# A change to a kernel

A Trainium2 kernel in raw Bass. Each change is traced through the code before it is run; then its result is given, and at the end why.

## The inputs

From the reference program:

~~~python
D_MODEL = 1024
BATCH = 1
SEQ = 256
DEPTH = 1
CHUNK = 64
N_META = 16
BLOCK = math.gcd(N_META, CHUNK)
N_MIXERS = 2
N_LAYERS_A = (DEPTH + N_MIXERS - 1) // N_MIXERS
N_LAYERS_B = DEPTH // N_MIXERS
EPS = 1e-6
D_FF = 2816
A_HEADS = 8
A_DK = D_MODEL // 2 // A_HEADS
A_DV = D_MODEL // A_HEADS
A_CONV = 4
A_QK = A_HEADS * A_DK
A_V = A_HEADS * A_DV
A_COLS = 2 * A_QK + 2 * A_V + 2 * A_HEADS
B_HEADS = 8
B_DK = 128
B_DV = D_MODEL // B_HEADS
B_F = B_HEADS * B_DK
B_I = B_HEADS * B_DV
B_COLS = 2 * B_F + 2 * B_I
DEPTH_2 = 2
HEAD_DIM = 64
N_ATT_HEADS = 8
ATT_WIDTH = N_ATT_HEADS * HEAD_DIM
N_CONV_GROUPS = 8
CONV_WIDTH = 512
MIX_WIDTH = ATT_WIDTH + CONV_WIDTH
IN_COLS = 4 * ATT_WIDTH + 4 * CONV_WIDTH
CONV_K = 3
DILATED_CONFIGS = ((128, 1), (512, 4), (2048, 16))
NUM_BUCKETS = 32
MAX_DISTANCE = 1024
Q_BLOCK = 128
_drawn_inputs = setup_inputs
def setup_inputs(seed=0):
    out = dict(first_inputs(seed))
    for name, value in second_inputs(seed + 1).items():
        if name != "x":
            out[name + "_2"] = value
    return out
def setup_inputs(seed=0):
    import zlib
    import numpy as np
    out = dict(_drawn_inputs(seed))
    spreads = {}
    factors = {'a_conv_b': 3.932, 'rel_bias_2': 3.425, 'post_norm_g_2': 4.11}
    for name, (base, spread) in spreads.items():
        noise = np.random.default_rng([zlib.crc32(name.encode()), seed]).standard_normal(out[name].shape)
        drawn = base * np.exp(spread * noise) if base else spread * noise
        out[name] = __import__('jax').numpy.asarray(drawn.astype(out[name].dtype))
    for name, factor in factors.items():
        out[name] = (out[name] * factor).astype(out[name].dtype)
    return out
~~~

## The kernel

This version passes the check below. Parts that the changes do not touch are left out, as marked.

~~~python
from contextlib import ExitStack
from functools import partial
import numpy as np
import concourse.bass as bass
from concourse import mybir
F32 = mybir.dt.float32
F32R = mybir.dt.float32r
ALU = mybir.AluOpType
ACT = mybir.ActivationFunctionType
AX_X = mybir.AxisListType.X
P = 128
D = 1024
KT = D // P
S = 256
NMETA = 16
T = S + NMETA
DFF = 2816
NF = DFF // P
NH = 8
EPS = 1e-6
NEG = -1.0e30
CH = 1024
NB_FFN = 2 * NF + NF
NB_A = 25 + 8
NB_L = 40
NCHUNK = 2 * NB_FFN + NB_A + 2 * NB_L
NADA = 48
V_NG = 0
V_CW = V_NG + 48
V_CB = V_CW + 32
V_BADA = V_CB + 8
V_PRE = V_BADA + 48
V_POST = V_PRE + 16
V_CW2 = V_POST + 16
V_C = V_CW2 + 24
V_GB = V_C + 8
NVEC = V_GB + 2
C_ID = 0
C_ONE = C_ID + 128
C_MASK = C_ONE + 128
C_EH = C_MASK + 272
C_SEL = C_EH + 64
NCONST = C_SEL + 1024
def bucket_of(rel):
    n = np.abs(rel)
    nf = np.maximum(n, 1).astype(np.float32)
    large = 8 + (np.log(nf / np.float32(8)) / np.float32(np.log(1024 / 8)) * np.float32(8)).astype(np.int32)
    large = np.minimum(large, 15)
    return np.where(rel > 0, 16, 0) + np.where(n < 8, n, large)
# ... lines 50 to 62 left out
    mult = (np.abs(rel) <= 64).astype(np.float64) + (rel % 4 == 0) + (rel % 16 == 0)
# ... lines 64 to 66 left out
class Eng:
    def __init__(self, sem):
        self.sem, self.n, self.ops, self.seen = sem, 0, [], {}
    def wait(self, *marks):
        for m in marks:
            if m is not None and self.seen.get(id(m[0]), 0) < m[1]:
                self.seen[id(m[0])] = m[1]
                self.ops.append((None, m))
    def __call__(self, fn, *after):
        self.wait(*after)
        self.n += 1
        self.ops.append((fn, (self.sem, 1)))
        return (self.sem, self.n)
    def quiet(self, fn, *after):
        self.wait(*after)
        self.ops.append((fn, None))
    def dma(self, fn, mark, *after):
        self.wait(*after)
        self.ops.append((fn, (mark[0], 16)))
        return mark
    def replay(self, eng):
        for fn, m in self.ops:
            if fn is None:
                eng.wait_ge(m[0], m[1])
            elif m is None:
                fn()
            else:
                fn().then_inc(m[0], m[1])
def build(nc, xT, wst, wada, vec, cst, tab, rb, outT):
    ctx = ExitStack()
    with ctx:
        def sb(name, shape, dt=F32, c=ctx):
            return c.enter_context(nc.sbuf_tensor(name, shape, dt))
        def sem(name):
            return ctx.enter_context(nc.semaphore(name))
        NRAW, NW, NADR = 5, 5, 3
        raw = sb("raw", [P, NRAW, CH])
        w1 = sb("w1", [P, NW, CH], F32R)
        w2 = sb("w2", [P, NW, CH], F32R)
        hT = sb("hT", [P, KT, T])
        u1 = sb("u1", [P, KT, T], F32R)
        u2 = sb("u2", [P, KT, T], F32R)
        yg = sb("yg", [P, KT, T])
        sq = sb("sq", [P, 4, T])
        sqa = sb("sqa", [P, 3, T])
        sqg = sb("sqg", [P, 2, T])
        hyg = sb("hyg", [P, 2, T])
        wts = sb("wts", [P, 12])
        sums = sb("sums", [P, 12])
        msh = sb("msh", [P, 4])
        rst2 = sb("rst2", [P, 4])
        tmp = sb("tmp", [P, 4, T])
        vc = sb("vc", [P, NVEC])
        cs = sb("cs", [P, NCONST])
        gh = sb("gh", [P, 24])
        cact = sb("cact", [P, KT])
        mod = sb("mod", [P, 48])
        G2 = sb("G2", [P, 2, KT])
        GP2 = sb("GP2", [P, 2, KT])
        sst = sb("sst", [P, 4])
        rst = sb("rst", [P, 4])
        eps3 = sb("eps3", [P, 4])
        Bt = sb("Bt", [P, NH, 384])
        ps = ctx.enter_context(nc.psum_tensor("ps", [P, 8, 512], F32))
        se = {k: sem("s_" + k) for k in ("pe", "act", "dve", "pool")}
        pe, act, dve, pool = (Eng(se[k]) for k in ("pe", "act", "dve", "pool"))
        sp = Eng(None)
# ... lines 134 to 140 left out
        drt = nc.dram_tensor("bias_rows", [NH, 512], F32)
        m_vec = sp.dma(partial(nc.sync.dma_start, vc[:, :], vec), (s_in[2], 16))
        m_x = []
# ... lines 144 to 150 left out
        def load():
            c = st["load"]
            st["load"] += 1
            m = (s_raw[c % NRAW], 16 * (c // NRAW + 1))
            landed[c] = sp.dma(partial(nc.sync.dma_start, raw[:, c % NRAW, :], wst[c]), m, freed.get(c - NRAW))
        def advance(upto):
            while st["split"] <= min(upto, NCHUNK - 1):
                c = st["split"]
                st["split"] += 1
                while st["load"] < min(c + NRAW, NCHUNK):
                    load()
                r, a, b = raw[:, c % NRAW, :], w1[:, c % NW, :], w2[:, c % NW, :]
                m = act(partial(nc.scalar.copy, a, r), landed[c], used.get(c - NW))
                split[c] = freed[c] = dve(partial(nc.vector.tensor_tensor, b, r, a.bitcast(F32), ALU.subtract),
                                          m, landed[c], used.get(c - NW))
        def chunk(ahead=True):
            c = st["use"]
            st["use"] += 1
            if ahead:
                advance(c + NW - 1)
            pe.wait(split[c])
            return c
        def done_chunk(c, mark):
            used[c] = mark
        free = {b: None for b in range(8)}
        rot = [0]
        def take():
            b = rot[0] % 4
            rot[0] += 1
            return b
        def tile_products(out, c, kt, x1, x2, first, last, mark):
            o = (kt % 8) * P
            a, b = w1[:, c % NW, o:o + P], w2[:, c % NW, o:o + P]
            pe.quiet(partial(nc.tensor.matmul, out, a, x1, start=first, stop=False))
            pe.quiet(partial(nc.tensor.matmul, out, a, x2, start=False, stop=False))
            f = partial(nc.tensor.matmul, out, b, x1, start=False, stop=last)
            return pe(f) if mark else pe.quiet(f)
        HB = 3
        ready = []
        def head(x1, x2, n, high, low, order=range(KT), hook=None, nb=HB):
            c_ = [chunk(i == 0) for i in range(nb)]
            b_ = [take() for _ in range(nb)]
            pe.wait(*[free[b] for b in b_])
            if high is um1:
                warm(5)
            for i, kt in enumerate(order):
                if hook:
                    hook(i)
                o = kt * P
                pe.wait(high[kt])
                for b, c in zip(b_, c_):
                    for w in (w1, w2):
                        pe.quiet(partial(nc.tensor.matmul, ps[:, b, 0:n], w[:, c % NW, o:o + P], x1[:, kt, :],
                                         start=i == 0 and w is w1, stop=False))
                pe.wait(low[kt])
                for b, c in zip(b_, c_):
                    f = partial(nc.tensor.matmul, ps[:, b, 0:n], w1[:, c % NW, o:o + P], x2[:, kt, :], start=False,
                                stop=i == KT - 1)
                    if i < KT - 1:
                        pe.quiet(f)
                    else:
                        m = pe(f)
                        done_chunk(c, m)
                        ready.append((b, m))
        def block(x1, x2, n, mid=None):
            if ready:
                return ready.pop(0)
            b = take()
            c = chunk()
            pe.wait(free[b])
            for kt in range(KT):
                if mid and kt == KT - 2:
                    mid()
                m = tile_products(ps[:, b, 0:n], c, kt, x1[:, kt, :], x2[:, kt, :], kt == 0, kt == KT - 1,
                                  kt == KT - 1)
            done_chunk(c, m)
            return b, m
        def row_of_tiles(n_out, n_k, x1, x2, n, evac, after, paired=True):
            t = 0
            c = None
            if n_k == KT:
                head(x1, x2, n, *after)
                for j in range(n_out):
                    evac(j, *block(x1, x2, n, partial(early_sums, n, paired) if j == n_out - 1 else None))
                return
            for j in range(n_out):
                b = take()
                pe.wait(free[b])
                for kt in range(n_k):
                    if j == n_out - 1 and kt == n_k // 2:
                        early_sums(n, paired)
                    pe.wait(after[kt] if j == 0 else None)
                    if t % 8 == 0:
                        c = chunk()
                    end = t % 8 == 7 or kt == n_k - 1
                    m = tile_products(ps[:, b, 0:n], c, t, x1[:, kt, :], x2[:, kt, :], kt == 0, kt == n_k - 1, end)
                    if t % 8 == 7:
                        done_chunk(c, m)
                    t += 1
                evac(j, b, m)
        ad = {"load": 0, "use": 0}
        sb_acc, sb_adr = {}, []
        ada_used, ada_land, acc_m = {}, {}, {}
        def ada_load():
            k = ad["load"]
            ad["load"] += 1
            adr = sb_adr[k // 24]
            ada_land[k] = sp.dma(partial(nc.sync.dma_start, adr[:, k % NADR, :], wada[k]),
                                 (s_ada[k % NADR], 16 * (k // NADR + 1)), ada_used.get(k - NADR))
        def ada_step(acc, guard=None):
            k = ad["use"]
            ad["use"] += 1
            kt, third = (k % 24) // 3, k % 3
            a, w, c = acc[:, 1024 * third:1024 * third + 1024], sb_adr[k // 24][:, k % NADR, :], cact[:, kt:kt + 1]
            if kt == 0:
                m = dve(partial(nc.vector.tensor_scalar, a, w, c, None, ALU.mult), ada_land[k], m_cact, guard)
            else:
                m = dve(partial(nc.vector.scalar_tensor_tensor, a, w, c, a, ALU.mult, ALU.add), ada_land[k],
                        acc_m[third])
            ada_used[k] = acc_m[third] = m
            if ad["load"] % 24:
                ada_load()
        def ada_sums(l, acc):
            b = 4
            for n in range(24):
                ad_q.append((l, n, b, partial(nc.tensor.matmul, ps[:, b, 256 + n:257 + n], acc[:, 128 * n:128 * n + 128],
                                              ones[:, 0:1], start=True, stop=True)))
        def warm(count):
            pe.wait(free[4], m_cst)
            for _ in range(count):
                pe.quiet(partial(nc.tensor.matmul, ps[:, 4, 0:128], ones, ones, start=True, stop=True))
        def fill(count):
            for _ in range(min(count, len(ad_q))):
                l, n, b, f = ad_q.pop(0)
                if n == 0:
                    pe.wait(free[b], *acc_m.values())
                if n < 23:
                    pe.quiet(f)
                else:
                    ad["done"] = (l, b, pe(f))
        def ada_bias():
            if "done" in ad:
                l, b, m = ad.pop("done")
                free[b] = mod_m[l] = dve(partial(nc.vector.tensor_tensor, mod[:, 24 * l:24 * l + 24], ps[:, b, 256:280],
                                                 vc[:, V_BADA + 24 * l:V_BADA + 24 * l + 24], ALU.add), m, m_vec)
        ad_q = []
        mod_m = {}
        sqr, sgr, hyr = [None] * 4, [None] * 2, [None] * 2
        state = {"sqi": 0}
        def tok_tiles(n):
            return [(0, 128), (128, 256)] + ([(256, 272)] if n == T else [])
        def sum_tiles(n):
            return [(16, 144), (144, 272), (0, 16)] if n == T else [(0, 128), (128, 256)]
        SUM_Y, SUM_G, SUM_C = (0, 2, 4), (1, 3, 5), (0, 1, 2)
        def column_sums(bank, src, n, w, cols, first, last, *after):
            pe.wait(*after, free[bank] if first else None)
            tt = sum_tiles(n)
            nw = w[1] - w[0]
            for j, (a, e) in enumerate(tt):
                f = partial(nc.tensor.matmul, ps[0:e - a, bank, cols[j]:cols[j] + nw], src[:, a:e],
                            wts[:, w[0]:w[1]], start=(first and j == 0), stop=last, skip_group_check=True)
                m = pe(f) if j == len(tt) - 1 else pe.quiet(f)
            return m
        W_ONE, W_TWO = (0, 1), (1, 2)
        def evac_tile(src, n, off, k, gain, gw, after, paired):
            i, i2 = state["sqi"] % 4, state["sqi"] % 2
            state["sqi"] += 1
            h, y = hT[:, k, off:off + n], yg[:, k, 0:n]
            to_yg = partial(nc.scalar.mul, y, src, gain)
            if k == 0:
                state["ya"] = act(partial(nc.scalar.activation, sqa[:, 0, 0:n], src, ACT.Square), after,
                                  state.get("early"))
                if paired:
                    state["ga"] = act(partial(nc.scalar.activation, sqa[:, 1, 0:n], src, ACT.Square, scale=gain))
                my = act(to_yg, after)
                if paired:
                    state["ca"] = dve(partial(nc.vector.tensor_tensor, sqa[:, 2, 0:n], y, h, ALU.mult), my,
                                      state.get("early"))
            elif k < KT - 1:
                q = act(partial(nc.scalar.activation, sq[:, i, 0:n], src, ACT.Square), after, sqr[i])
                sqr[i] = state["ya"] = pool(partial(nc.gpsimd.tensor_tensor, sqa[:, 0, 0:n], sqa[:, 0, 0:n],
                                                    sq[:, i, 0:n], ALU.add), q, state["ya"])
                if paired:
                    q = act(partial(nc.scalar.activation, sqg[:, i2, 0:n], src, ACT.Square, scale=gain), sgr[i2])
                    sgr[i2] = state["ga"] = pool(partial(nc.gpsimd.tensor_tensor, sqa[:, 1, 0:n], sqa[:, 1, 0:n],
                                                         sqg[:, i2, 0:n], ALU.add), q, state["ga"])
                my = act(to_yg, after)
                if paired:
                    c = dve(partial(nc.vector.tensor_tensor, hyg[:, i2, 0:n], y, h, ALU.mult), my, hyr[i2])
                    hyr[i2] = state["ca"] = dve(partial(nc.vector.tensor_tensor, sqa[:, 2, 0:n], sqa[:, 2, 0:n],
                                                        hyg[:, i2, 0:n], ALU.add), c, state["ca"])
            else:
                q = act(partial(nc.scalar.activation, sq[:, i, 0:n], src, ACT.Square), after, sqr[i])
                if ad_q:
                    fill(2)
                else:
                    warm(2)
                c = None
                if paired:
                    sqr[i] = column_sums(7, sq[:, i, :], n, gw, SUM_Y, False, True, q)
                    c = dve(partial(nc.vector.scalar_tensor_tensor, hyg[:, i2, 0:n], src, gain, h, ALU.mult,
                                    ALU.mult), q, hyr[i2])
                    hyr[i2] = state["sum_c"] = column_sums(5, hyg[:, i2, :], n, W_TWO, SUM_C, False, True, c)
                else:
                    sqr[i] = column_sums(7, sq[:, i, :], n, W_ONE, SUM_Y, False, True, q)
                state["sum"] = sqr[i]
                my = act(to_yg, after, c)
            return my
        def early_sums(n, paired):
            m = column_sums(7, sqa[:, 0, :], n, W_ONE, SUM_Y, True, False, state["ya"])
            if paired:
                column_sums(7, sqa[:, 1, :], n, W_ONE, SUM_G, False, False, state["ga"])
                m = column_sums(5, sqa[:, 2, :], n, W_TWO, SUM_C, True, False, state["ca"])
            state["early"] = m
        def spread(bank, n, col, m):
            for j, (a, e) in enumerate(sum_tiles(n)):
                mm = pe(partial(nc.tensor.matmul, ps[:, bank, a:e], col[0:e - a, j:j + 1].broadcast_to([e - a, P]),
                                cs[0:e - a, C_ID:C_ID + e - a], start=True, stop=True), m, free[bank])
            return mm
        def rms_broadcast(n):
            tt = sum_tiles(n)
            nt = len(tt)
            m = dve(partial(nc.vector.tensor_scalar, sst[:, 0:2], ps[:, 7, 0:4:2], EPS, None, ALU.add),
                    state["sum"], state.get("pow"))
            if nt == 3:
                m = dve(partial(nc.vector.tensor_scalar, sst[0:16, 2:3], ps[0:16, 7, 4:5], EPS, None, ALU.add))
            free[7] = m
            m = state["pow"] = pool(partial(nc.gpsimd.tensor_tensor, rst[:, 0:nt], sst[:, 0:nt], eps3[:, 0:nt],
                                            ALU.pow), m, m_eps, state.get("bc"))
            if ad_q:
                fill(2)
            else:
                warm(3)
            state["bc"] = spread(6, n, rst, m)
            ada_bias()
            return state["bc"]
        def rms_pair(n):
            nt = len(sum_tiles(n))
            m = dve(partial(nc.vector.tensor_scalar, sst[:, 0:2], ps[:, 7, 0:4:2], EPS, None, ALU.add),
                    state["sum"], state.get("pow"))
            if nt == 3:
                m = dve(partial(nc.vector.tensor_scalar, sst[0:16, 2:3], ps[0:16, 7, 4:5], EPS, None, ALU.add))
            m1 = state["pow"] = pool(partial(nc.gpsimd.tensor_tensor, rst[:, 0:nt], sst[:, 0:nt], eps3[:, 0:nt],
                                             ALU.pow), m, m_eps, state.get("bc"))
            mc = dve(partial(nc.vector.tensor_copy, sums[:, 0:4], ps[:, 7, 0:4]))
            if nt == 3:
                mc = dve(partial(nc.vector.tensor_copy, sums[0:16, 4:6], ps[0:16, 7, 4:6]))
            free[7] = mc
            mc = dve(partial(nc.vector.tensor_copy, sums[:, 6:8], ps[:, 5, 0:2]), state["sum_c"])
            if nt == 3:
                mc = dve(partial(nc.vector.tensor_copy, sums[0:16, 8:9], ps[0:16, 5, 2:3]))
            free[5] = mc
            if ad_q:
                fill(4)
            else:
                warm(4)
            r1 = spread(6, n, rst, m1)
            rows = [P, P, 16]
            dve.wait(mc, m1)
            for j in range(nt):
                p = rows[j]
                g, c = SUM_G[j], 6 + SUM_C[j]
                mt = dve(partial(nc.vector.scalar_tensor_tensor, sst[0:p, j:j + 1], sums[0:p, g:g + 1],
                                 rst[0:p, j:j + 1], sums[0:p, c:c + 1], ALU.mult, ALU.add))
            dve.wait(mt)
            for j in range(nt):
                p = rows[j]
                mt = dve(partial(nc.vector.scalar_tensor_tensor, msh[0:p, j:j + 1], sst[0:p, j:j + 1],
                                 rst[0:p, j:j + 1], msh[0:p, j:j + 1], ALU.mult, ALU.add), state.get("pow2"))
            mt = dve(partial(nc.vector.tensor_scalar, msh[:, 0:nt], msh[:, 0:nt], EPS, None, ALU.max), mt)
            m2 = state["pow2"] = pool(partial(nc.gpsimd.tensor_tensor, rst2[:, 0:nt], msh[:, 0:nt], eps3[:, 0:nt],
                                              ALU.pow), mt, state.get("bc2"))
            if ad_q:
                fill(3)
            else:
                warm(3)
            r2 = spread(5, n, rst2, m2)
            ada_bias()
            state["bc"], state["bc2"] = r1, r2
            return r1, r2
        tmpr = [None] * 4
        ustate = {"use": None}
        um, um1 = {}, {}
        def normalise(n, off, gain, shift, r_mark, h_marks, extra=None, step=None, bank=6):
            out = []
            for k in range(KT):
                i = k % 4
                if step:
                    step(k)
                m = dve(partial(nc.vector.scalar_tensor_tensor,
                    tmp[:, i, 0:n], hT[:, k, off:off + n], gain(k), ps[:, bank, 0:n], ALU.mult, ALU.mult),
                    r_mark, h_marks[k], tmpr[i], extra)
                last = m
                if shift is None:
                    a = act(partial(nc.scalar.copy, u1[:, k, 0:n], tmp[:, i, 0:n]), m, ustate["use"])
                    out.append((k, i, a, None))
                else:
                    a = act(partial(nc.scalar.activation, u1[:, k, 0:n], tmp[:, i, 0:n], ACT.Identity,
                                                                  bias=shift(k)), m, ustate["use"])
                    out.append((k, i, a, shift(k)))
                um1[k] = a
                if k >= 1:
                    low(out, n)
            free[bank] = last
            low(out, n)
            return None
        def add_and_normalise(n, off, ygm, hm, gain, shift, extra=None):
            r1, r2 = rms_pair(n)
            mul, res = {}, {}
            def scaled(k):
                if k < KT:
                    mul[k] = dve(partial(nc.vector.tensor_tensor, yg[:, k, 0:n], yg[:, k, 0:n], ps[:, 6, 0:n],
                                         ALU.mult), r1, ygm[k])
                    if k == KT - 1:
                        free[6] = mul[k]
            def added(k):
                if k < KT:
                    eng, e = (dve, nc.vector) if k in (0, 4) else (pool, nc.gpsimd)
                    res[k] = eng(partial(e.tensor_tensor, hT[:, k, off:off + n], hT[:, k, off:off + n],
                                         yg[:, k, 0:n], ALU.add), mul[k], hm[k])
            def step(k):
                if k == 0:
                    for kk in range(2):
                        scaled(kk)
                        added(kk)
                scaled(k + 2)
                added(k + 2)
            normalise(n, off, gain, shift, r2, res, extra, step, 5)
            return [res[k] for k in range(KT)]
        def low(out, n):
            k, i, a, s = out.pop(0)
            if s is None:
                m = dve(partial(nc.vector.tensor_tensor, u2[:, k, 0:n], tmp[:, i, 0:n],
                                                        u1[:, k, 0:n].bitcast(F32), ALU.subtract), a)
            else:
                m = dve(partial(nc.vector.scalar_tensor_tensor, u2[:, k, 0:n], tmp[:, i, 0:n], s,
                                                               u1[:, k, 0:n].bitcast(F32), ALU.add,
                                                               ALU.subtract), a)
            tmpr[i] = m
            um[k] = m
        def sums_of(n, off, h_marks, np_=5):
# ... lines 492 to 510 left out
            state["early"] = column_sums(7, sqa[:, 0, :], n, W_ONE, SUM_Y, True, False, acc, m_wts)
            state["sum"] = sqr[c] = column_sums(7, sq[:, c, :], n, W_ONE, SUM_Y, False, True, m)
            return rms_broadcast(n)
        for _ in range(3):
# ... lines 515 to 517 left out
        dve.wait(m_sst)
        m_th = act(partial(nc.scalar.activation, tmp[:, 0, 0:8], vc[:, V_C:V_C + 8], ACT.Tanh, scale=0.5), m_vec)
        m_t = dve(partial(nc.vector.scalar_tensor_tensor, tmp[:, 1, 0:8], tmp[:, 0, 0:8], 1.0, vc[:, V_C:V_C + 8],
                                                         ALU.add, ALU.mult), m_th, m_vec)
        m_cact = dve(partial(nc.vector.tensor_scalar, cact[:, :], tmp[:, 1, 0:8], 0.5, None, ALU.mult), m_t)
        for i, g in enumerate((1, 5)):
            m_gh = dve(partial(nc.vector.tensor_scalar, gh[:, 8 * i:8 * i + 8],
                                                                vc[:, V_NG + 8 * g:V_NG + 8 * g + 8],
                                                                0.5, None, ALU.mult))
        tmpr[0] = tmpr[1] = m_cact
        dve(partial(nc.vector.memset, wts[:, :], 1.0 / D))
        m_wts = dve(partial(nc.vector.memset, wts[:, 1:2], 2.0 / D), (dve.sem, dve.n))
        def gain_weight(stage, g):
            c = 3 + 2 * stage
            dve(partial(nc.vector.scalar_tensor_tensor, wts[:, c:c + 1], g, 1.0 / D, g, ALU.mult, ALU.mult),
                (dve.sem, dve.n))
            return (c - 1, c + 1)
        w_ffn = [gain_weight(0, gh[:, 7:8]), gain_weight(1, gh[:, 15:16])]
        w_mix = [gain_weight(2, vc[:, V_NG + 31:V_NG + 32])]
        pe.wait(m_cst)
        rbs = sb("rbs", [32, 8])
        ygf = yg[:, :, :].rearrange("p k t -> p (k t)")
        tb, brow = ygf[0:32, 0:1024], ygf[0:8, 1088:1600]
        m_sel = sp.dma(partial(nc.sync.dma_start, cs[0:8, C_SEL:NCONST], cst[0:8, C_SEL:NCONST]), (s_in[1], 16))
        m_msk = sp.dma(partial(nc.sync.dma_start, cs[:, C_MASK:C_EH + 64], cst[:, C_MASK:C_EH + 64]),
# ... lines 543 to 545 left out
        def bias_rows():
            b = take()
            m = pe(partial(nc.tensor.matmul, ps[0:8, b, 0:512], rbs[:, :], tb[:, 0:512], start=True, stop=True),
                   m_tb, m_rb, free[b])
            m = free[b] = dve(partial(nc.vector.tensor_tensor, brow, ps[0:8, b, 0:512], tb[0:8, 512:1024],
                                                              ALU.add), m)
            dst = bass.AP(tensor=drt, offset=0, ap=[[512, NH], [1, 512]])
            return m, sp.dma(partial(nc.sync.dma_start, dst, brow), (s_in[5], 16), m)
        def bias_tile(h, w):
            src = bass.AP(tensor=drt, offset=512 * h, ap=[[1, P], [1, 384]])
            return sp.dma(partial(nc.sync.dma_start, Bt[:, h, :], src), (s_in[5], 32 + 16 * h), w)
        br_m = {}
        def ffn(n, gh_of, guard, hm, off, gw):
            fx = ExitStack()
            h1 = sb(f"h1_{n}", [P, NF, n], F32R, fx)
            h2 = sb(f"h2_{n}", [P, NF, n], F32R, fx)
            sb_acc[n] = sb(f"acc_{n}", [P, 3072], F32, fx)
            sb_adr.append(sb(f"adr_{n}", [P, NADR, CH], F32, fx))
            hf = sb(f"hf_{n}", [P, 2, n], F32, fx)
            si = sb(f"si_{n}", [P, 2, n], F32, fx)
            fx.close()
            x1, x2 = u1[:, :, 0:n], u2[:, :, 0:n]
            pend = []
            hfr = [None, None]
            hmk = {}
            acc = sb_acc[n]
            act.wait(guard)
            dve.wait(guard)
            sp.wait(guard)
            for _ in range(NADR):
                ada_load()
            def finish():
                j, m = pend.pop(0)
                i = j % 2
                a = act(partial(nc.scalar.copy, h1[:, j, :], hf[:, i, :]), m)
                hmk[j] = hfr[i] = dve(partial(nc.vector.tensor_tensor, h2[:, j, :], hf[:, i, :],
                                                                 h1[:, j, :].bitcast(F32), ALU.subtract), a)
            head(x1, x2, n, um1, um, nb=2 if n == T else HB)
            for j in range(NF):
                i = j % 2
                if j:
                    ada_step(acc)
                if j == 8 and n == T:
                    br_m.update(zip("md", bias_rows()))
                bg, mg = block(x1, x2, n)
                s = free[bg] = act(partial(nc.scalar.activation, si[:, i, :], ps[:, bg, 0:n], ACT.Silu), mg, hfr[i])
                bu, mu = block(x1, x2, n)
                m = free[bu] = dve(partial(nc.vector.tensor_tensor, hf[:, i, :], si[:, i, :], ps[:, bu, 0:n],
                                                                   ALU.mult), s, mu, hfr[i])
                pend.append((j, m))
                if len(pend) > 1:
                    finish()
            ustate["use"] = mu
            finish()
            act.wait(br_m["d"], m_gh)
            def evac(j, b, mk):
                if j < 3:
                    ada_step(acc)
                if j == 5:
                    ada_sums(0 if n == T else 1, acc)
                    fill(15)
                free[b] = ygm[j] = evac_tile(ps[:, b, 0:n], n, off, j, gh_of(j), gw, mk, True)
            ygm = {}
            row_of_tiles(KT, NF, h1, h2, n, evac, hmk)
            return ygm
        def add_back(n, off, ygm, hm):
            r = rms_broadcast(n)
            res, mul = {}, {}
            def add(k):
                eng, e = (pool, nc.gpsimd) if k in (1, 3, 5) else (dve, nc.vector)
                res[k] = eng(partial(e.tensor_tensor, hT[:, k, off:off + n], hT[:, k, off:off + n],
                                     yg[:, k, 0:n], ALU.add), mul[k], hm[k])
            for k in range(KT):
                mul[k] = dve(partial(nc.vector.tensor_tensor, yg[:, k, 0:n], yg[:, k, 0:n], ps[:, 6, 0:n],
                                     ALU.mult), r, ygm[k])
                if k:
                    add(k - 1)
            free[6] = mul[KT - 1]
            add(KT - 1)
            return [res[k] for k in range(KT)]
        def vg(i):
            return lambda k: vc[:, V_NG + 8 * i + k:V_NG + 8 * i + k + 1]
        hm = m_x
# ... lines 629 to 633 left out
        ygm = ffn(T, lambda j: gh[:, j:j + 1], None, hm, 0, w_ffn[0])
        hm = add_and_normalise(T, 0, ygm, hm, vg(2), None)
        m_G = {}
# ... lines 637 to 643 left out
        SW = sb("SW", [P, 2, 416], F32, ax)
        og = sb("og", [P, NH, S], F32, ax)
        y1 = sb("y1", [P, NH, S], F32R, ax)
        y2 = sb("y2", [P, NH, S], F32R, ax)
# ... lines 648 to 656 left out
        x1, x2 = u1[:, :, :], u2[:, :, :]
        mz = dve(partial(nc.vector.memset, zp[:, :, 0:3], 0.0))
        act.wait((dve.sem, dve.n))
        head(x1, x2, T, um1, um)
        b, m = block(x1, x2, T)
# ... lines 662 to 682 left out
        gm = {}
        def log_gates(stage):
            if stage == 0:
                m = dve(partial(nc.vector.tensor_scalar, fx_, fx_, vc[0:8, V_GB + 1:V_GB + 2], None, ALU.add), m_f0)
# ... lines 687 to 724 left out
        def gate_block(h):
            b, m = block(x1[:, :, 16:T], x2[:, :, 16:T], S)
            ogm[h] = free[b] = act(partial(nc.scalar.activation, og[:, h, :], ps[:, b, 0:S], ACT.Tanh, scale=0.5), m)
# ... lines 728 to 736 left out
        COL = [(0, 0, 256, 128), (256, 112, 256, 128), (400, 240, 256, 16)]
        swm, yw = {}, {}
# ... lines 739 to 789 left out
        def output(h, m_r):
            bb, half = 4 + h % 2, h // nh_
            np_ = nh_ * (half + 1)
            mb = pe(partial(nc.tensor.matmul, ps[:, bb, 0:S], cs[0:np_, C_SEL + 128 * h:C_SEL + 128 * h + 128],
                            rows[0:np_, 2 + half, :], start=True, stop=True), m_r, free[bb])
            m = free[bb] = dve(partial(nc.vector.scalar_tensor_tensor,
                numT[:, h, 0:S], numT[:, h, 0:S], 0.5, ps[:, bb, 0:S], ALU.mult, ALU.mult), mb, numm[h])
            m = dve(partial(nc.vector.scalar_tensor_tensor,
                og[:, h, :], og[:, h, :], 1.0, numT[:, h, 0:S], ALU.add, ALU.mult), m, ogm[h])
            a = act(partial(nc.scalar.copy, y1[:, h, :], og[:, h, :]), m)
            pend_y.append((h, a))
            yw1[h] = a
            if len(pend_y) > 1:
                low_y()
        def low_y():
            h, a = pend_y.pop(0)
            yw[h] = dve(partial(nc.vector.tensor_tensor, y2[:, h, :], og[:, h, :], y1[:, h, :].bitcast(F32),
                                ALU.subtract), a)
        pend_y, yw1 = [], {}
# ... lines 809 to 827 left out
        low_y()
        ygm = {}
        def last_outputs(i):
            if i == 3:
                output(4, m_r1)
                output(5, m_r1)
            elif 4 <= i < 6:
                output(i + 2, m_r1)
            elif i == 6:
                low_y()
        def evac_mix(gain, gw, ygm, paired=True):
            def evac(j, b, mk_):
                free[b] = ygm[j] = evac_tile(ps[:, b, 0:S], S, 16, j, gain(j), gw, mk_, paired)
            return evac
        row_of_tiles(KT, KT, y1, y2, S, evac_mix(vg(3), w_mix[0], ygm), (yw1, yw, range(KT), last_outputs))
        hm = add_and_normalise(S, 16, ygm, hm, vg(4), None)
        guard = (pe.sem, pe.n)
        ygm = ffn(S, lambda j: gh[:, 8 + j:9 + j], guard, hm, 16, w_ffn[1])
        def layer_gains(l):
            dve.wait(mod_m[l])
            m_G = dve(partial(nc.vector.scalar_tensor_tensor,
                G2[:, l, :], mod[:, 24 * l + 8:24 * l + 16], 1.0, vc[:, V_PRE + 8 * l:V_PRE + 8 * l + 8],
                ALU.add, ALU.mult))
            m_G = dve(partial(nc.vector.tensor_tensor,
                GP2[:, l, :], mod[:, 24 * l + 16:24 * l + 24], vc[:, V_POST + 8 * l:V_POST + 8 * l + 8], ALU.mult))
            return m_G, gain_weight(3, GP2[:, l, 7:8]) if l == 0 else None
        def layer(l, ygm, hm):
            hm = add_and_normalise(S, 16, ygm, hm, lambda k: G2[:, l, k:k + 1],
                                   lambda k: mod[:, 24 * l + k:24 * l + k + 1], m_G[l][0])
            if l == 0:
                m_G[1] = layer_gains(1)
            ygm = {}
            lx = ExitStack()
            qk = sb(f"qk{l}", [P, 8, S], F32, lx)
            Vt = sb(f"Vt{l}", [P, 2, 512], F32, lx)
            sg = sb(f"sg{l}", [P, 4, S], F32, lx)
            Sb = sb(f"Sb{l}", [P, 2, 2, S], F32, lx)
            PT = sb(f"PT{l}", [P, 2, 2, S], F32, lx)
# ... lines 866 to 868 left out
            cw_ = sb(f"cw{l}", [P, 5, S], F32, lx)
            m1 = sb(f"m1{l}", [P, 8, S], F32R, lx)
            m2 = sb(f"m2{l}", [P, 8, S], F32R, lx)
            lx.close()
            pool.wait((pe.sem, pe.n))
            g = (pe.sem, pe.n)
            act.wait(g)
            dve.wait(g)
            act.wait((dve.sem, dve.n))
            dve.wait((act.sem, act.n))
            x1, x2 = u1[:, :, 0:S], u2[:, :, 0:S]
            qm, ex, nrm, ptm, mx, mx1 = {}, {}, {}, {}, {}, {}
# ... lines 881 to 903 left out
            def silu2(dst, b, m, w, wr=None):
                a = act(partial(nc.scalar.activation, w, ps[:, b, 0:S], ACT.Tanh, scale=0.5), m, wr)
                q = free[b] = dve(partial(nc.vector.scalar_tensor_tensor, dst, w, 1.0, ps[:, b, 0:S], ALU.add,
                                                                         ALU.mult), a)
                return q
# ... lines 909 to 928 left out
            def weights2(h):
                i = h % 2
                r_ = dve(partial(nc.vector.reciprocal, st_[:, i, 4:6], st_[:, i, 2:4]), ex[h])
                for t in range(2):
                    nrm[h] = pool(partial(nc.gpsimd.tensor_scalar, Sb[:, i, t, :], Sb[:, i, t, :],
                                         st_[:, i, 4 + t:5 + t], None, ALU.mult), r_)
# ... lines 935 to 946 left out
            def values(h):
# ... lines 948 to 953 left out
                if hp:
                    k = h // 2
                    dve.wait(mx.get(k - 2))
                    m = free[6] = dve(partial(nc.vector.scalar_tensor_tensor,
                        at[:, k % 2, :], sg[:, k, :], 0.5, ps[:, 6, S - 1::-1], ALU.mult, ALU.mult), mo, sgm[k])
                    todo.append(partial(split_mix, k, at[:, k % 2, :], m))
            def split_mix(k, src, m):
                a = act(partial(nc.scalar.copy, m1[:, k, :], src), m)
                mx1[k] = a
                mx[k] = pool(partial(nc.gpsimd.tensor_tensor, m2[:, k, :], src, m1[:, k, :].bitcast(F32),
                                     ALU.subtract), a)
                return mx[k]
# ... lines 966 to 969 left out
            def split_conv(j, m):
                cm["x"] = split_mix(4 + j, cw_[:, 2, :], m)
            wr = None
            first = [2 * h for h in range(NH)]
            for at_ in range(21):
# ... lines 975 to 996 left out
                elif part == 1:
                    cm["cu"] = free[b] = dve(partial(nc.vector.tensor_tensor, cu[:, 1:S + 1], cw_[:, 0, :],
                                                     ps[:, b, 0:S], ALU.mult), m, cm["u"], cm.get("t"))
                    m = dve(partial(nc.vector.tensor_scalar, cw_[:, 1, :], cu[:, 0:S], cwt(0), None, ALU.mult),
                            cm["cu"])
                    m = dve(partial(nc.vector.scalar_tensor_tensor, cw_[:, 1, :], cu[:, 1:S + 1], cwt(1),
                                    cw_[:, 1, :], ALU.mult, ALU.add), m)
                    cm["t"] = dve(partial(nc.vector.scalar_tensor_tensor, cw_[:, 1, :], cu[:, 2:S + 2], cwt(2),
                                          cw_[:, 1, :], ALU.mult, ALU.add), m)
                elif part == 2:
                    cm["b"] = free[b] = dve(partial(nc.vector.scalar_tensor_tensor, cw_[:, 2, :], cw_[:, 1, :], 0.5,
                                                    ps[:, b, 0:S], ALU.mult, ALU.mult), m, cm["t"], cm.get("x"))
                else:
                    dve.wait(cm.get("p"))
                    wr = silu2(cw_[:, 3, :], b, m, cw_[:, 4, :], wr)
                    m = cm["p"] = pool(partial(nc.gpsimd.tensor_tensor, cw_[:, 2, :], cw_[:, 2, :], cw_[:, 3, :],
                                               ALU.mult), wr, cm["b"])
                    cm["x"] = None
                    todo.append(partial(split_conv, j, m))
            ustate["use"] = (pe.sem, pe.n)
            row_of_tiles(KT, KT, m1, m2, S, evac_mix(lambda j: GP2[:, l, j:j + 1], m_G[l][1], ygm, l == 0),
                         (mx1, mx, (0, 1, 2, 4, 5, 6, 7, 3)), l == 0)
            return ygm, hm
        m_G[0] = layer_gains(0)
        ygm, hm = layer(0, ygm, hm)
        ygm, hm = layer(1, ygm, hm)
        hm = add_back(S, 16, ygm, hm)
        for i, (a, e) in enumerate(((0, 3), (3, 6), (6, 8))):
            m = sp.dma(partial(nc.sync.dma_start, outT[:, a:e, :], hT[:, a:e, 16:T]), (s_out, 16 * (i + 1)),
                       *hm[a:e])
        sp.wait(m)
        with nc.Block() as blk:
            @blk.sync
            def _(e):
                sp.replay(e)
            @blk.tensor
            def _(e):
                pe.replay(e)
            @blk.vector
            def _(e):
                dve.replay(e)
            @blk.scalar
            def _(e):
                act.replay(e)
            @blk.gpsimd
            def _(e):
                pool.replay(e)
def kernel(x, meta_tokens, norm_gains, ffn_w_in, ffn_w_out, a_w_in, a_conv_w, a_conv_b, a_gate_b, a_w_out,
# ... lines 1045 to 1048 left out
    A = np.asarray
    def cols(w):
        w = A(w)
        n = w.shape[1] // P
        return w.reshape(KT, P, n, P).transpose(2, 1, 0, 3).reshape(n, P, CH)
    def tiles(w):
        w = A(w)
        k = w.shape[0] // P
        t = w.reshape(k, P, KT, P).transpose(2, 0, 1, 3).reshape(k * KT // 8, 8, P, P)
        return t.transpose(0, 2, 1, 3).reshape(-1, P, CH)
    def ffn_chunks(i):
        g = cols(A(ffn_w_in)[0, i])
        gu = np.stack([g[:NF], g[NF:]], 1).reshape(2 * NF, P, CH)
        return [gu, tiles(A(ffn_w_out)[0, i])]
# ... lines 1063 to 1080 left out
    def col(v):
        v = A(v)
        return v.reshape(-1, P).T
# ... lines 1084 to 1094 left out
    aps = [nc.dram_tensor(k, list(v.shape), F32, kind="ExternalInput").ap() for k, v in arrays.items()]
    out = nc.dram_tensor("outT", [P, KT, S], F32, kind="ExternalOutput").ap()
# ... lines 1097 to 1101 left out
~~~

## The check

Each version is built for the chip and then run in the instruction-level simulator with its race detector on. The run must end, and the outputs must be finite and agree with the reference within bounds. A version can fail by a data race, a semaphore race, a deadlock, NaN or inf, wrong values, a read of memory that it has not written, or a refusal by the build. The simulator fills memory that was never written with NaN and refuses most reads of bytes that still belong to an earlier tile.

## Change 1, to the kernel above

~~~diff
--- before.py
+++ after.py
@@ -111,7 +111,8 @@
         sqa = sb("sqa", [P, 3, T])
         sqg = sb("sqg", [P, 2, T])
         hyg = sb("hyg", [P, 2, T])
-        wts = sb("wts", [P, 12])
+        wts = sb("wts", [P, 24])
+        dz = sb("dz", [P, 256], F32R)
         sums = sb("sums", [P, 12])
         msh = sb("msh", [P, 4])
         rst2 = sb("rst2", [P, 4])
@@ -192,7 +193,7 @@
             b_ = [take() for _ in range(nb)]
             pe.wait(*[free[b] for b in b_])
             if high is um1:
-                warm(5)
+                dense(6)
             for i, kt in enumerate(order):
                 if hook:
                     hook(i)
@@ -231,7 +232,7 @@
             if n_k == KT:
                 head(x1, x2, n, *after)
                 for j in range(n_out):
-                    evac(j, *block(x1, x2, n, partial(early_sums, n, paired) if j == n_out - 1 else None))
+                    evac(j, *block(x1, x2, n, partial(early_sums, n, paired) if late or j == n_out - 1 else None))
                 return
             for j in range(n_out):
                 b = take()
@@ -279,6 +280,10 @@
             pe.wait(free[4], m_cst)
             for _ in range(count):
                 pe.quiet(partial(nc.tensor.matmul, ps[:, 4, 0:128], ones, ones, start=True, stop=True))
+        def dense(count):
+            pe.wait(free[4], m_dz)
+            for _ in range(count):
+                pe.quiet(partial(nc.tensor.matmul, ps[:, 4, 0:256], dz[:, 0:128], dz[:, :], start=True, stop=True))
         def fill(count):
             for _ in range(min(count, len(ad_q))):
                 l, n, b, f = ad_q.pop(0)
@@ -312,56 +317,66 @@
                 m = pe(f) if j == len(tt) - 1 else pe.quiet(f)
             return m
         W_ONE, W_TWO = (0, 1), (1, 2)
+        late = []
         def evac_tile(src, n, off, k, gain, gw, after, paired):
             i, i2 = state["sqi"] % 4, state["sqi"] % 2
             state["sqi"] += 1
             h, y = hT[:, k, off:off + n], yg[:, k, 0:n]
             to_yg = partial(nc.scalar.mul, y, src, gain)
-            if k == 0:
+            last = k == KT - 1
+            pooled = not paired or gw
+            if k == 0 and pooled:
                 state["ya"] = act(partial(nc.scalar.activation, sqa[:, 0, 0:n], src, ACT.Square), after,
                                   state.get("early"))
                 if paired:
                     state["ga"] = act(partial(nc.scalar.activation, sqa[:, 1, 0:n], src, ACT.Square, scale=gain))
-                my = act(to_yg, after)
-                if paired:
-                    state["ca"] = dve(partial(nc.vector.tensor_tensor, sqa[:, 2, 0:n], y, h, ALU.mult), my,
-                                      state.get("early"))
-            elif k < KT - 1:
+            else:
                 q = act(partial(nc.scalar.activation, sq[:, i, 0:n], src, ACT.Square), after, sqr[i])
+            if not pooled:
+                w = (W_MIX + 2 * k, W_MIX + 2 * k + 2)
+                def row_sums():
+                    sqr[i] = state["sum"] = column_sums(7, sq[:, i, :], n, w, SUM_Y, k == 0, last, q)
+                if not last:
+                    late.append(row_sums)
+            elif 0 < k and not last:
                 sqr[i] = state["ya"] = pool(partial(nc.gpsimd.tensor_tensor, sqa[:, 0, 0:n], sqa[:, 0, 0:n],
                                                     sq[:, i, 0:n], ALU.add), q, state["ya"])
                 if paired:
                     q = act(partial(nc.scalar.activation, sqg[:, i2, 0:n], src, ACT.Square, scale=gain), sgr[i2])
                     sgr[i2] = state["ga"] = pool(partial(nc.gpsimd.tensor_tensor, sqa[:, 1, 0:n], sqa[:, 1, 0:n],
                                                          sqg[:, i2, 0:n], ALU.add), q, state["ga"])
+            if not last:
                 my = act(to_yg, after)
-                if paired:
+                if paired and k == 0:
+                    state["ca"] = dve(partial(nc.vector.tensor_tensor, sqa[:, 2, 0:n], y, h, ALU.mult), my,
+                                      state.get("early"))
+                elif paired:
                     c = dve(partial(nc.vector.tensor_tensor, hyg[:, i2, 0:n], y, h, ALU.mult), my, hyr[i2])
                     hyr[i2] = state["ca"] = dve(partial(nc.vector.tensor_tensor, sqa[:, 2, 0:n], sqa[:, 2, 0:n],
                                                         hyg[:, i2, 0:n], ALU.add), c, state["ca"])
+                return my
+            c = None
+            if not paired:
+                warm(2)
+                sqr[i] = state["sum"] = column_sums(7, sq[:, i, :], n, W_ONE, SUM_Y, False, True, q)
             else:
-                q = act(partial(nc.scalar.activation, sq[:, i, 0:n], src, ACT.Square), after, sqr[i])
-                if ad_q:
-                    fill(2)
+                state["early"] = column_sums(5, sqa[:, 2, :], n, W_TWO, SUM_C, True, False, state["ca"])
+                if pooled:
+                    sqr[i] = state["sum"] = column_sums(7, sq[:, i, :], n, gw, SUM_Y, False, True, q)
                 else:
-                    warm(2)
-                c = None
+                    row_sums()
+                c = dve(partial(nc.vector.scalar_tensor_tensor, hyg[:, i2, 0:n], src, gain, h, ALU.mult,
+                                ALU.mult), q, hyr[i2])
+                hyr[i2] = state["sum_c"] = column_sums(5, hyg[:, i2, :], n, W_TWO, SUM_C, False, True, c)
+            return act(to_yg, after, c)
+        def early_sums(n, paired):
+            while late:
+                late.pop(0)()
+            if "ya" in state:
+                column_sums(7, sqa[:, 0, :], n, W_ONE, SUM_Y, True, False, state.pop("ya"))
+                state["early"] = (pe.sem, pe.n)
                 if paired:
-                    sqr[i] = column_sums(7, sq[:, i, :], n, gw, SUM_Y, False, True, q)
-                    c = dve(partial(nc.vector.scalar_tensor_tensor, hyg[:, i2, 0:n], src, gain, h, ALU.mult,
-                                    ALU.mult), q, hyr[i2])
-                    hyr[i2] = state["sum_c"] = column_sums(5, hyg[:, i2, :], n, W_TWO, SUM_C, False, True, c)
-                else:
-                    sqr[i] = column_sums(7, sq[:, i, :], n, W_ONE, SUM_Y, False, True, q)
-                state["sum"] = sqr[i]
-                my = act(to_yg, after, c)
-            return my
-        def early_sums(n, paired):
-            m = column_sums(7, sqa[:, 0, :], n, W_ONE, SUM_Y, True, False, state["ya"])
-            if paired:
-                column_sums(7, sqa[:, 1, :], n, W_ONE, SUM_G, False, False, state["ga"])
-                m = column_sums(5, sqa[:, 2, :], n, W_TWO, SUM_C, True, False, state["ca"])
-            state["early"] = m
+                    state["early"] = column_sums(7, sqa[:, 1, :], n, W_ONE, SUM_G, False, False, state["ga"])
         def spread(bank, n, col, m):
             for j, (a, e) in enumerate(sum_tiles(n)):
                 mm = pe(partial(nc.tensor.matmul, ps[:, bank, a:e], col[0:e - a, j:j + 1].broadcast_to([e - a, P]),
@@ -377,12 +392,8 @@
             free[7] = m
             m = state["pow"] = pool(partial(nc.gpsimd.tensor_tensor, rst[:, 0:nt], sst[:, 0:nt], eps3[:, 0:nt],
                                             ALU.pow), m, m_eps, state.get("bc"))
-            if ad_q:
-                fill(2)
-            else:
-                warm(3)
+            warm(3)
             state["bc"] = spread(6, n, rst, m)
-            ada_bias()
             return state["bc"]
         def rms_pair(n):
             nt = len(sum_tiles(n))
@@ -400,10 +411,7 @@
             if nt == 3:
                 mc = dve(partial(nc.vector.tensor_copy, sums[0:16, 8:9], ps[0:16, 5, 2:3]))
             free[5] = mc
-            if ad_q:
-                fill(4)
-            else:
-                warm(4)
+            dense(4)
             r1 = spread(6, n, rst, m1)
             rows = [P, P, 16]
             dve.wait(mc, m1)
@@ -420,12 +428,8 @@
             mt = dve(partial(nc.vector.tensor_scalar, msh[:, 0:nt], msh[:, 0:nt], EPS, None, ALU.max), mt)
             m2 = state["pow2"] = pool(partial(nc.gpsimd.tensor_tensor, rst2[:, 0:nt], msh[:, 0:nt], eps3[:, 0:nt],
                                               ALU.pow), mt, state.get("bc2"))
-            if ad_q:
-                fill(3)
-            else:
-                warm(3)
+            dense(6)
             r2 = spread(5, n, rst2, m2)
-            ada_bias()
             state["bc"], state["bc2"] = r1, r2
             return r1, r2
         tmpr = [None] * 4
@@ -470,11 +474,10 @@
                                          yg[:, k, 0:n], ALU.add), mul[k], hm[k])
             def step(k):
                 if k == 0:
-                    for kk in range(2):
-                        scaled(kk)
-                        added(kk)
-                scaled(k + 2)
-                added(k + 2)
+                    scaled(0)
+                    added(0)
+                scaled(k + 1)
+                added(k + 1)
             normalise(n, off, gain, shift, r2, res, extra, step, 5)
             return [res[k] for k in range(KT)]
         def low(out, n):
@@ -527,13 +530,14 @@
         tmpr[0] = tmpr[1] = m_cact
         dve(partial(nc.vector.memset, wts[:, :], 1.0 / D))
         m_wts = dve(partial(nc.vector.memset, wts[:, 1:2], 2.0 / D), (dve.sem, dve.n))
-        def gain_weight(stage, g):
-            c = 3 + 2 * stage
-            dve(partial(nc.vector.scalar_tensor_tensor, wts[:, c:c + 1], g, 1.0 / D, g, ALU.mult, ALU.mult),
+        m_dz = dve(partial(nc.vector.tensor_copy, dz[:, :], hT[:, 0, 0:256]), m_x[0])
+        W_MIX = 6
+        def gain_weight(c, g, n=1):
+            dve(partial(nc.vector.scalar_tensor_tensor, wts[:, c + 1:c + 2 * n:2], g, 1.0 / D, g, ALU.mult, ALU.mult),
                 (dve.sem, dve.n))
-            return (c - 1, c + 1)
-        w_ffn = [gain_weight(0, gh[:, 7:8]), gain_weight(1, gh[:, 15:16])]
-        w_mix = [gain_weight(2, vc[:, V_NG + 31:V_NG + 32])]
+            return (c, c + 2)
+        w_ffn = [gain_weight(2, gh[:, 7:8]), gain_weight(4, gh[:, 15:16])]
+        gain_weight(W_MIX, vc[:, V_NG + 24:V_NG + 32], KT)
         pe.wait(m_cst)
         rbs = sb("rbs", [32, 8])
         ygf = yg[:, :, :].rearrange("p k t -> p (k t)")
@@ -603,7 +607,9 @@
                     ada_step(acc)
                 if j == 5:
                     ada_sums(0 if n == T else 1, acc)
-                    fill(15)
+                    fill(24)
+                if j == 6:
+                    ada_bias()
                 free[b] = ygm[j] = evac_tile(ps[:, b, 0:n], n, off, j, gh_of(j), gw, mk, True)
             ygm = {}
             row_of_tiles(KT, NF, h1, h2, n, evac, hmk)
@@ -835,11 +841,11 @@
                 output(i + 2, m_r1)
             elif i == 6:
                 low_y()
-        def evac_mix(gain, gw, ygm, paired=True):
+        def evac_mix(gain, ygm, paired=True):
             def evac(j, b, mk_):
-                free[b] = ygm[j] = evac_tile(ps[:, b, 0:S], S, 16, j, gain(j), gw, mk_, paired)
+                free[b] = ygm[j] = evac_tile(ps[:, b, 0:S], S, 16, j, gain(j), None, mk_, paired)
             return evac
-        row_of_tiles(KT, KT, y1, y2, S, evac_mix(vg(3), w_mix[0], ygm), (yw1, yw, range(KT), last_outputs))
+        row_of_tiles(KT, KT, y1, y2, S, evac_mix(vg(3), ygm), (yw1, yw, range(KT), last_outputs))
         hm = add_and_normalise(S, 16, ygm, hm, vg(4), None)
         guard = (pe.sem, pe.n)
         ygm = ffn(S, lambda j: gh[:, 8 + j:9 + j], guard, hm, 16, w_ffn[1])
@@ -850,10 +856,12 @@
                 ALU.add, ALU.mult))
             m_G = dve(partial(nc.vector.tensor_tensor,
                 GP2[:, l, :], mod[:, 24 * l + 16:24 * l + 24], vc[:, V_POST + 8 * l:V_POST + 8 * l + 8], ALU.mult))
-            return m_G, gain_weight(3, GP2[:, l, 7:8]) if l == 0 else None
+            if l == 0:
+                gain_weight(W_MIX, GP2[:, l, :], KT)
+            return m_G
         def layer(l, ygm, hm):
             hm = add_and_normalise(S, 16, ygm, hm, lambda k: G2[:, l, k:k + 1],
-                                   lambda k: mod[:, 24 * l + k:24 * l + k + 1], m_G[l][0])
+                                   lambda k: mod[:, 24 * l + k:24 * l + k + 1], m_G[l])
             if l == 0:
                 m_G[1] = layer_gains(1)
             ygm = {}
@@ -1014,7 +1022,7 @@
                     cm["x"] = None
                     todo.append(partial(split_conv, j, m))
             ustate["use"] = (pe.sem, pe.n)
-            row_of_tiles(KT, KT, m1, m2, S, evac_mix(lambda j: GP2[:, l, j:j + 1], m_G[l][1], ygm, l == 0),
+            row_of_tiles(KT, KT, m1, m2, S, evac_mix(lambda j: GP2[:, l, j:j + 1], ygm, l == 0),
                          (mx1, mx, (0, 1, 2, 4, 5, 6, 7, 3)), l == 0)
             return ygm, hm
         m_G[0] = layer_gains(0)
~~~

### Trace

**1. The diff, in order.**
- `wts` grows from 12 to 24 columns; new `dz`, [P,256] F32R.
- `head`: `warm(5)` becomes `dense(6)`, bank 4 columns 0:256.
- `row_of_tiles`: `mid` is also passed while `late` is non-empty.
- `evac_tile` and `early_sums`: a new non-pooled path with deferred `row_sums` into bank 7. The first bank 5 sum moves to the last tile, and `state["ya"]` is popped.
- `rms_broadcast` and `rms_pair`: `fill` and `ada_bias` go, and `dense` comes in.
- `step`: lookahead falls from two to one.
- Setup: `m_dz`, `W_MIX = 6`, and `gain_weight` with strided columns.
- `ffn`: `fill(24)` at j=5, `ada_bias()` at j=6.
- `evac_mix`, `layer_gains` and `layer` drop the gain-weight tuple.

**2. Space.** Growth is 1024 + 48 bytes.
- Printed persistent tensors: `raw`, `w1`, `w2` 61440; `hT`, `u1`, `u2`, `yg` 34816; `sq`, `sqa`, `sqg`, `hyg` 11968; `tmp` 4352; `vc` 808; `cs` 6464; `Bt` 12288; `dz` 1024; small ones about 704. Sum about 133864.
- FFN scope at n=272: `h1`, `h2` 47872; `acc` 12288; `adr` 12288; `hf`, `si` 4352. Sum 76800.
- Total about 210664, against roughly 208 KiB = 212992 usable by the Trainium skill's account of SBUF. About 2.3 KB is left before padding.
- Lines 134 to 140 and part of the mixer scope are left out, so an exact total cannot be formed. The printed part fits.

**3. Is `dz` written before use, and legal?** `m_dz` is a VectorE `tensor_copy` of `hT[:, 0, 0:256]` after `m_x[0]`. The same list serves as `hm`, whose entry 0 gates the read-modify-write of all of `hT[:, 0, :]`. The DMA lines are left out. `dense` waits `m_dz`; both operands are F32R like `w1` with `u1`, K=128, M=128, N=256, so the output is 1 KiB inside bank 4. The first `dense` call is traced in `ffn(T)`, after `m_dz` exists. Later writes of `hT` tile 0 are DVE ops with waits in between. Written first, and legal.

**4. Could `dense` overwrite the adaptive sums in bank 4?** They sit in columns 256 to 279.
- `ada_step` runs for j=1..21 (21) and evac j=0,1,2 (3), 24 in all. At evac 5, `ada_sums` queues 24 and `fill(24)` drains them; n=0 waits `*acc_m.values()`, n=23 gives `ad["done"]`.
- At evac 6, `ada_bias` waits that mark and sets `free[4]`.
- Between the two, PE issues only tile 6's products, in a bank 0..3.
- Every later `dense` or `warm` waits `free[4]`, so the DVE read and a PE write cannot meet in the bank.
- `mod_m[0]` and `mod_m[1]` are both set before `layer_gains`.

No lost result and no collision.

**5. Weight columns.** `gain_weight(2)` writes slice 3:4:2, column 3, and returns (2,4). `gain_weight(4)` writes column 5. `gain_weight(6, ..., 8)` writes 7:22:2, which is 7, 9, ..., 21: eight columns for eight gains. Tile k uses `(6+2k, 8+2k)`: the even column is 1/D from the memset, the odd one g_k²/D. For k=7 that is 20:22, inside 24. The mixer gain `vg(3)` is V_NG+24..31, matching. `layer_gains(0)` rewrites them from `GP2[:, 0, :]`, with `(dve.sem, dve.n)` ordering the read after the GP2 write. PE's mixer reads ended before `state["sum"]`, awaited by DVE in `rms_pair`. PE reads the new values only after waiting on later DVE marks such as `um`.

**6. Do the deferred sums run once each, in order?** Non-pooled, KT=8, HB=3.
- j=0,1,2: `block` returns from `ready` and ignores `mid`; `late` becomes rs0, rs1, rs2.
- j=3: `mid` at kt=6 runs rs0 (first=True, waits `free[7]`), rs1, rs2. Evac 3 appends rs3.
- j=4: rs3; j=5: rs4; j=6: rs5; j=7: rs6. Evac 7 calls `row_sums()` with last=True.

Each call of `evac_tile` owns its `k`, `i`, `w`, `q`, so the closures do not share values. `q` is not reassigned on this path.

**7. Is an `sq` slot overwritten before its deferred read?** Four slots, eight increments per stage. Evac 4 reuses evac 0's slot and waits its `sqr[i]`, set by rs0 during block 3, already traced. Evac 5 and 6 reuse slots read by rs1 and rs2. Evac 7 reuses evac 3's slot, read by rs3 in block 4. The first four wait the previous stage's marks. Closed by `after, sqr[i]`.

**8. Accumulation bits in bank 7.** The Trainium skill's PSUM page says a starting matmul clears the whole bank for the quadrants it writes, and later non-starting ones overwrite clear columns. rs0 j=0 starts at columns 0:2 over 128 partitions; j=1 at 2:4 finds clear bits. Later tiles add. Results are Σy²/D in 0,2 and Σg²y²/D in 1,3, what `rms_pair` reads. On the paired pooled path, `sqa0` starts, then `sqa1` fills columns 1,3,5, then `gw` adds both. Bank 7 is now opened at block 3; the hook outputs use banks 4 and 5 and run inside `head`, so no printed user of bank 7 comes between.

**9. Bank 5 and `sqa` reuse.** Bank 5 now starts at evac 7 from `state["ca"]`, waits `free[5]`, and the `hyg` sum follows with first=False. `state["early"]` is that PE mark, later than any read of `sqa` 0 and 1, so the next k=0 writes wait long enough. Layer 1 at k=0 waits layer 0's. Unpaired `early_sums` uses `(pe.sem, pe.n)`, exactly the sum just marked.

**10. Is a stale `ya` summed in the non-pooled mixers?** Each FFN's `early_sums` at j=7, kt=11 pops it, and the mixers never set it. `sums_of` is partly left out, but runs before `ffn(T)`, which resets and pops the key.

**11. Can PE and ACT block each other?** PE at block 3 waits q of evac 2, which needs only block 2's mark and older `sqr`. The split for block j's lookahead is placed on ACT after evac j-1 and waits block j-1's mark, already produced. No cycle.

**12. Last tile.** ACT squares src, then DVE reads the same bank after `q`, then ACT copies after `c`. The three bank reads stay serial.

**13. Lookahead.** step(0) makes tiles 0 and 1; step(k) makes k+1; step(6) makes 7 and sets `free[6]`. Tile k's normalise finds `res[k]`, and its `mul[k]` precedes it on DVE.

**14. Removed waits.** Pool no longer waits on ACT squares in the mixers, but its following `pow` waits DVE, itself after `state["sum"]`. The FFN guard mark still follows the last `spread`, which waits that pool op. Reuse of scope memory stays covered.

**15. Weighing.** No printed line yields a fault. The riskiest new access is the deferred read of `sq`, closed by `sqr[i]` being set one block before the slot returns. What remains is the thin space margin and the unseen `m_x` lines. The forecast is a pass.

Verdict before the run: it passes the check (chance of passing: 85 in 100).

### Result

The version passed the check. It also gave the right result on a Trainium2 chip.

## Why change 1 passed

A near version failed with a data race:

~~~text
PsumBankConflict: PSUM bank conflict (core 0): DVE READ(ps) and the earlier PE WRITE(ps) both use PSUM bank 4, partitions 0-31, and nothing orders them: the earlier instruction is PE instruction #1651 and engine DVE is only synchronized with PE instructions through #1642.
Prior Instruction I-2411 :  PE Matmult out=[dt.float32@ps_set+2048:[[4096, 128], [1, 256]]] in=[dt.float32r@dz_set:[[256, 128], [1, 256]], dt.float32r@dz_set:[[256, 128], [1, 128]]] start_tensor_calc=True stop_tensor_calc=True tile_size=(128, 128) tile_position=(0, 0) 
[cut]
~~~

From that version to this one:

~~~diff
--- before.py
+++ after.py
@@ -393,10 +393,6 @@
             m = state["pow"] = pool(partial(nc.gpsimd.tensor_tensor, rst[:, 0:nt], sst[:, 0:nt], eps3[:, 0:nt],
                                             ALU.pow), m, m_eps, state.get("bc"))
-            if ad_q:
-                fill(2)
-            else:
-                warm(3)
+            warm(3)
             state["bc"] = spread(6, n, rst, m)
-            ada_bias()
             return state["bc"]
         def rms_pair(n):
@@ -416,8 +412,5 @@
                 mc = dve(partial(nc.vector.tensor_copy, sums[0:16, 8:9], ps[0:16, 5, 2:3]))
             free[5] = mc
-            if ad_q:
-                fill(3)
-            else:
-                dense(4)
+            dense(4)
             r1 = spread(6, n, rst, m1)
             rows = [P, P, 16]
@@ -438,5 +431,4 @@
             dense(6)
             r2 = spread(5, n, rst2, m2)
-            ada_bias()
             state["bc"], state["bc2"] = r1, r2
             return r1, r2
@@ -616,5 +608,7 @@
                 if j == 5:
                     ada_sums(0 if n == T else 1, acc)
-                    fill(21)
+                    fill(24)
+                if j == 6:
+                    ada_bias()
                 free[b] = ygm[j] = evac_tile(ps[:, b, 0:n], n, off, j, gh_of(j), gw, mk, True)
             ygm = {}
~~~

The delicate place is bank 4. It holds the adaptive sums in columns 256 to 279 and also takes the dummy products of `dense`.

In the near version `fill(21)` left three sums. `fill(3)` in `rms_pair` issued them, and the last set `ad["done"]`. `dense(6)` then wrote bank 4, and only afterwards did `ada_bias()` place the DVE read `ps[:, b, 256:280]`, waiting on the mark of the last sum. The `pe.wait(free[4], m_dz)` in `dense` could not help, because in this stretch `free[4]` is renewed only inside `ada_bias` (the mixer's `output` renews it too, but later).

The message names a DVE read, the PE write from `dz`, bank 4, and DVE synchronised only through #1642. Likely #1642 is the last sum: three `spread` matmuls at n=272 plus six dense ones end at #1651.

This version issues all 24 sums with `fill(24)` at j=5 and calls `ada_bias()` at j=6. Between them PE has only tile 6's products, in banks 0 to 3. `free[b] = mod_m[l] = dve(...)` is therefore recorded before the next `dense` is traced, and PE waits for it. Different columns do not separate the accesses: the Trainium skill's PSUM page counts a collision per bank and quadrant, and the checker's message names the bank and partitions 0-31.

The trace in hindsight. Step 4 decided it: it counted 21 + 3 calls of `ada_step`, followed the 24 sums to `ad["done"]`, and closed the bank with `free[4]`.

Statements in steps 14 and 15 are false. Step 14 says that Pool no longer waits on ACT squares "in the mixers"; that holds for the first mixer and layer 0, while layer 1 is unpaired, so `pooled` is true and its Pool adds still wait on them. Step 15 says `sqr[i]` is "set one block before the slot returns". That holds for evac 0's slot only (block 3, evac 4). Evac 1's slot is marked two blocks ahead (block 3, evac 5), and those of evac 2 and 3 three ahead (block 3, evac 6; block 4, evac 7). The closure stands.

The space figures recount to 210664 bytes. Step 15 ranked `sq` as riskiest, while the near run failed in bank 4. The pass settles the doubts over the space margin and the left-out `m_x` lines for the build and the simulator; the correct chip run is separate evidence.

To carry over. When filler matmuls share a PSUM bank and quadrant with a pending result, check that the reader is issued, and its mark stored in the bank's `free` entry, before the next filler is issued; a filler that waits on an older mark, while the reader waits only on the mark of the result, leaves the read unordered even in other columns.
